# Two-layer decoder trunk with linear recurrence, latent attention and MLP

A Trainium2 kernel in raw Bass, and a series of changes to it. Each change is traced through the code, then its result is given.

The kernel runs two layers over 1074 token columns, each with a convolution and gated linear recurrence, an eight-head latent attention and an MLP in four groups. Weights stream through two `raw` buffers; the scalar engine makes high parts, the vector engine low parts, and the tensor engine forms each weight product in three passes, in one of two PSUM slots of three banks. Attention is a pipeline over 19 key and query pairs per head: scores rotate over banks 0 to 2, value products follow three pairs later into banks 5 to 7, and the maxima of the next head are computed alongside. Every engine runs its own instruction stream. They are ordered by named semaphores whose waits are offset in layer `L` by `L * PER[name]`, so the increments per layer must equal `PER`.

## The inputs

The reference program's inputs, by name, type and shape:

~~~text
x_prompt: float32 [1, 1024, 1024]
x_sample: float32 [1, 32, 1024]
cache_ckv: float32 [2, 1, 128, 256]
cache_kpe: float32 [2, 1, 128, 32]
state_lru_h: float32 [2, 1, 512]
state_conv: float32 [2, 1, 3, 512]
meta_tokens: float32 [16, 1024]
norm_mix_g: float32 [2, 1024]
w_in: float32 [2, 1024, 2080]
q_norm_g: float32 [2, 768]
w_uq: float32 [2, 768, 768]
kv_norm_g: float32 [2, 256]
w_ukv: float32 [2, 256, 1024]
conv_w: float32 [2, 4, 512]
conv_b: float32 [2, 512]
w_gate_a: float32 [2, 8, 64, 64]
b_gate_a: float32 [2, 512]
w_gate_x: float32 [2, 8, 64, 64]
b_gate_x: float32 [2, 512]
lru_lambda: float32 [2, 512]
attn_out_g: float32 [2, 512]
lru_out_g: float32 [2, 512]
w_out: float32 [2, 1024, 1024]
norm_mlp_g: float32 [2, 1024]
w_up: float32 [2, 1024, 4096]
w_down: float32 [2, 4096, 1024]
final_norm_g: float32 [1024]
~~~

## The kernel

This version passes the check below. Parts that the changes do not touch are left out, as marked.

~~~python
from contextlib import ExitStack
import numpy as np
import concourse.bass as bass
from concourse import mybir
F32 = mybir.dt.float32
F32R = mybir.dt.float32r
ALU = mybir.AluOpType
ACT = mybir.ActivationFunctionType
AX_X = mybir.AxisListType.X
P = 128
DM, SEQ, DEPTH, DEC, PAST = 1024, 1024, 2, 32, 128
NMETA, QL, KVL, ROPE, NOPE, NH, LRU, ATT, CW, DFF = 16, 768, 256, 32, 64, 8, 512, 512, 4, 4096
VD = 64
EPS = 1e-6
SM_SCALE = float((NOPE + ROPE) ** -0.5)
STREAM = NMETA + SEQ
TOK = STREAM + DEC
T = TOK + 2
CH = T // 3
KW = 1296
KCH = KW // 3
PAST_A, META2, OWN2 = TOK, TOK + PAST, TOK + PAST + NMETA
PAST_B, KEY_END = OWN2 + DEC, OWN2 + DEC + NMETA
SAMPLE_END = OWN2
LAST_KEYS, SAMPLE_KEYS = 8 * P, 9 * P
assert SAMPLE_KEYS == PAST_A + PAST - 48 and LAST_KEYS + 64 == PAST_A + NMETA and KEY_END == SAMPLE_KEYS + 112
GELU_C = float(np.sqrt(2.0 / np.pi))
B_XR, B_GR, B_CKV, B_KR = [0, 1, 2, 3], [4, 5, 7, 8], [10, 11], 13
B_GATE = [6, 9, 12, 15]
B_CQ = [14, 16, 17, 18, 19, 20]
B_UQ, B_UK, B_UV = 21, 27, 28
B_OY, B_OO, B_MLP = 29, 34, 38
GROUPS, GT = 4, 8
NB = B_MLP + GROUPS * 2 * GT
U_XR, U_GR, U_GATE, U_CKV = [0, 1, 2, 3], [4, 5, 8, 9], [6, 10, 14, 18], [12, 13]
U_KR, U_CQ = 16, [17, 20, 21, 22, 23, 24]
U_UQ, U_K, U_V = [25, 26, 27, 28, 29, 30], 31, 35
U_OY, U_OO, U_MLP = [45 + _c for _c in range(8)], 53, 61
NU = U_MLP + GROUPS * 2 * GT
SUM_MIX, SUM_KV, SUM_Y, SUM_Q, SUM_O, SUM_MLP = 1, 2, 3, 4, 5, 6
SUM_AT = {SUM_KV: U_CQ[1], SUM_Y: U_CQ[4], SUM_Q: U_UQ[1], SUM_O: U_OY[4], SUM_MLP: U_MLP}
def sum_at(n, layer):
    return (U_XR[0] if layer else U_XR[1]) if n == SUM_MIX else SUM_AT[n]
def slot_of(u):
    return u % 2 if u < U_V else (u + 1) % 2
READ = {U_KR: ("kr_ev", 1)}
# ... lines 47 to 63 left out
LAST_UNIT = {}
# ... lines 65 to 75 left out
OY_ORDER = [5, 6, 7, 0, 1, 2, 3, 4]
OY_TILES = [OY_ORDER[0:2], OY_ORDER[2:4], OY_ORDER[4:6], OY_ORDER[6:7], OY_ORDER[7:]]
# ... lines 78 to 81 left out
WCOLS = {b: 1024 for b in range(NB)}
# ... lines 83 to 87 left out
V_GMIX, V_QG, V_KVG, V_CW, V_CB, V_BA, V_BX, V_LAM, V_AG, V_LG, V_MG, V_GNEXT = 0, 8, 14, 16, 32, 36, 40, 44, 48, 52, 56, 64
NVEC = 72
Q_BANKS = [(0, 336), (336, 720), (720, TOK)]
def first_seen(t):
    return 0 if t == 0 else P * t - 48
def block_pair(t, bank):
    lo_, hi_ = Q_BANKS[bank][0], min(Q_BANKS[bank][1], STREAM)
    q0 = max(lo_, first_seen(t))
    return t, P * t, q0, hi_ - q0, "diag" if first_seen(t) >= lo_ else "whole"
LAST_PAIR = (8, LAST_KEYS, STREAM - 64, 64 + DEC, "last")
SAMPLE_PAIR = (9, SAMPLE_KEYS, STREAM, DEC, "sample")
PAIRS = ([block_pair(t, 0) for t in (0, 1, 2)] + [block_pair(t, 1) for t in (3, 0, 4, 1, 5, 2)]
         + [block_pair(6, 2), SAMPLE_PAIR] + [block_pair(t, 2) for t in (0, 7, 1, 2)] + [LAST_PAIR] + [block_pair(t, 2) for t in (3, 4, 5)])
NP = len(PAIRS)
LAG = 3
OUT_LAG = LAG + 1
MX_AT = list(range(2, 13))
MX_END = MX_AT[-1] + 1
INVERT_AT = 10
Y_AT = [3, 6, 9, 14]
DVE_CHAIN = 86
VTILES = [P * t for t in range(10)]
VW = 65 * NH
def group(q0):
    return max(b for b in range(3) if Q_BANKS[b][0] <= q0)
def o_place(q0):
    return 5 + group(q0), q0 - Q_BANKS[group(q0)][0]
FIRST = [min(i for i, x in enumerate(PAIRS) if group(x[2]) == g) for g in range(3)]
LAST = [max(i for i, x in enumerate(PAIRS) if group(x[2]) == g) for g in range(3)]
assert all(PAIRS[FIRST[g]][2:4] == (Q_BANKS[g][0], min(Q_BANKS[g][1], STREAM) - Q_BANKS[g][0]) for g in range(3))
assert PAIRS.index(SAMPLE_PAIR) < PAIRS.index(LAST_PAIR)
N_PART = 4
def diagonal(tile, part, c0, n):
    return [(0, P, c0, n - 64, tile, part), (64, P, c0 + n - 64, 64, tile, part + 1)]
def first_query(tile):
    return NMETA + P * tile
MAXES = [
# ... lines 125 to 137 left out
NMX = len(MAXES)
P_RING = 3
def p_kind(g):
    return PAIRS[g % NP][4]
def p_offset(i):
    return 48 if PAIRS[i][4] == "diag" and PAIRS[i][0] == 0 else 0
# ... lines 144 to 151 left out
RINGS = {"diag": P_RING, "whole": P_RING, "last": 1, "sample": 1}
BUF, P_BEFORE = [], []
# ... lines 154 to 158 left out
O_BANKS = [5, 6, 7]
BANK_FIRST = [FIRST[0], FIRST[1], FIRST[2]]
BANK_LAST = [LAST[0], LAST[1], LAST[2]]
def trunk(nc, xT, wst, vec, fgain, ropeC, ropeS, ident_in, past_ckv, past_kpe, h0, conv0,
          yT, ckv_out, kpe_out, h_out, conv_out, x_scr, sum_scr):
    ctx = ExitStack()
    with ctx:
        enter = ctx.enter_context
        TB, KB = T * 4, KW * 4
        total = 6 * 4096 + 8 * TB + 16 * TB + 8 * TB + 256 + 4 * TB + 2 * KB + KB + 2 * TB + TB
        base = -(-nc.sbuf_base // 32) * 32
        enter(nc.sbuf_tensor("arena", [P, (total + 64) // 4], F32))
# ... lines 171 to 176 left out
        def place(name, region, offset, cols, dt=F32):
            return nc.alloc_sbuf_tensor_at(name, [P, cols], dt, offset=regions[region] + offset, align_bytes=8)
        def tiles(name, region, first, n, dt=F32):
            return [place(f"{name}{i}", region, (first + i) * TB, T, dt) for i in range(n)]
        raw = [place(f"raw{i}", "W", i * 4096, 1024) for i in range(2)]
# ... lines 182 to 216 left out
        def p_tile(g):
            kind = p_kind(g)
            buf = pd[BUF[g]] if kind == "diag" else pn[BUF[g]] if kind == "whole" else pl if kind == "last" else ps_
            return buf[:, p_offset(g % NP):]
# ... lines 221 to 231 left out
        def sb(name, shape, dt=F32):
            return enter(nc.sbuf_tensor(name, shape, dt))
# ... lines 234 to 249 left out
        ps = enter(nc.psum_tensor("ps", [P, 8, 512], F32))
        PER = {}
        def sem(name, per_layer=0):
            s = enter(nc.semaphore(name))
            PER[name] = per_layer
            S[name] = s
        S = {}
        for name, per in (
# ... lines 258 to 268 left out
            ("y_sq", 4), ("y_sum", 3), ("y_n", 4), ("v_one", 1), ("v_ev", 10), ("kf", 4),
            ("kslot_hi", 2), ("kslot_lo", 2),
            ("slot1_set", 2), ("p_zero", 5), ("qn_hi", NH), ("q_hi", NH), ("k_hi", NH), ("q_lo", NH), ("s", NH * NP), ("p", NH * NP),
            ("pv", NH * NP), ("mxmm", NH * NMX), ("mxred", NH * NMX), ("mxc", NH), ("mxt", NH), ("mt_hi", NH), ("mt_lo", NH),
            ("aug", 32 * NH), ("aug_few", 32 * NH), ("o_ev", 3 * NH), ("s_ev", 3 * NH), ("sum_out", 16 * NH), ("sum_in", 16 * 4), ("inv", 4), ("inv_out", 16 * 4),
            ("inv_in", 16 * NH), ("o", 4), ("o_sq", 4), ("o_sum", 3), ("o_hi", 4), ("o_lo", 4),
            ("y_hi", 4), ("y_lo", 4), ("oy_ev", 8), ("oo_ev", 8), ("xm_hi", 8), ("xm_lo", 8), ("xm_sq", 8), ("xm_sum", 7),
            ("relu", GROUPS * GT), ("f_sq", GROUPS * GT), ("f_hi", GROUPS * GT), ("f_lo", GROUPS * GT), ("res_add", 8 + GROUPS * 8),
            ("yout", 8), ("y_st", 0),
        ):
            sem(name, per)
        block = enter(nc.Block())
        def col(c):
            return vecs[:, c:c + 1]
        def chunks(tile):
            return tile[:, 0:T].rearrange("p (c n) -> p c n", c=3)
        def slot(u):
            return ps[:, 3 * slot_of(u):3 * slot_of(u) + 3, 0:CH]
        SUM_END = 2 * 512
        def sum_rest(s):
            return ps[:, 3 * s + 2, CH:CH + T - SUM_END]
        def half(e):
            return slice(64 * e, 64 * e + 64)
        PE_ROWS, KEY_ROWS = [slice(64, 96), slice(0, 32)], [slice(64, 97), slice(0, 64)]
        SHIFT_ROW = [96, 32]
        MAX_ROWS, ALL_ROWS = [96, P], [97, P]
        def flat_sums(j):
            return sum_scr[2 * j:2 * j + 2, :].rearrange("a (r n) -> (a r) n", r=8)
        def slot_parts(h):
            j, e = h // 2, h % 2
            return (qs[e], qn[j], half(e)), (qs[e], ra[j], PE_ROWS[e]), (ks[e], kf[j], half(e))
        @block.sync
        def _(sp):
# ... lines 302 to 308 left out
            for L in range(DEPTH):
                def w(name, k):
                    assert k > 0, name
                    sp.wait_ge(S[name], L * PER[name] + k)
                def load(b):
                    w("w_lo", b)
                    sp.dma_start(raw[b % 2][:, :], wst[L * NB + b]).then_inc(S[f"raw{b % 2}"], 16)
# ... lines 316 to 330 left out
                sp.dma_start(sinT[:, :], ropeS).then_inc(S["table_in"], 16)
                with sp.Fori(2, 14) as i:
                    for n in (0, 1):
                        sp.wait_ge(S["w_lo"], L * NB + 2 * i + n)
                        sp.dma_start(raw[n][:, :], wst[L * NB + 2 * i + n]).then_inc(S[f"raw{n}"], 16)
                def turned(h):
                    src = qr[h // 4][32 * (h % 4):32 * (h % 4) + 32, :]
                    sp.dma_start(ra[h // 2][PE_ROWS[h % 2], :], src).then_inc(S[f"ra{h // 4}"], 16)
# ... lines 339 to 351 left out
                for h in range(NH + 1):
                    if h < NH:
# ... lines 354 to 358 left out
                        for part, rows in ((0, mth), (1, mtl)):
                            if part == 1:
                                w("mt_lo", h + 1)
                            q = qs[e][part][r, NMETA:STREAM].bitcast(F32).rearrange("a (t n) -> a t n", t=8)
                            sp.dma_start(q, rows[0:8, :].bitcast(F32)).then_inc(S["aug"], 16)
# ... lines 364 to 369 left out
                    if h >= 1:
                        k = h - 1
                        w("s_ev", 3 * (k + 1))
                        sp.dma_start(sum_scr[k:k + 1, :], srow[64 * (k % 2):64 * (k % 2) + 1, 0:TOK]).then_inc(S["sum_out"], 16)
                        if k % 2 == 1:
# ... lines 375 to 378 left out
                            sp.dma_start(comp[:, :], flat_sums(j)).then_inc(S["sum_in"], 16)
                with sp.Fori(16, NB // 2) as i:
                    for n in (0, 1):
                        sp.wait_ge(S["w_lo"], L * NB + 2 * i + n)
# ... lines 383 to 388 left out
        def _(pe):
            PASSES = (("h", "h"), ("h", "l"), ("l", "h"))
            for L in range(DEPTH):
                def w(name, k):
                    assert k > 0, name
                    pe.wait_ge(S[name], L * PER[name] + k)
                def take(u):
                    if u in U_XR[0:2]:
                        if L:
                            pe.wait_ge(S["res_add"], L * PER["res_add"] - 1 + u)
                        return
                    if u == U_XR[2] and L == 0:
# ... lines 401 to 406 left out
                def product(dst, u, b, woff, rhs_h, rhs_l, ready=None):
                    w("w_lo", b + 2)
                    take(u)
                    n = len(rhs_h)
                    for k in range(n):
                        if ready:
                            ready(k)
                        for i, (a, c) in enumerate(PASSES):
                            wt = (whi if a == "h" else wlo)[b % 2][:, woff + 128 * k:woff + 128 * k + 128]
                            r = (rhs_h if c == "h" else rhs_l)[k]
                            for q in range(3):
                                mm = nc.tensor.matmul(dst(q), wt, r(q), start=(k == 0 and i == 0), stop=(k == n - 1 and i == 2))
                    mm.then_inc(S["mm"], 1)
                def tok(tile):
                    return lambda q: tile[:, q * CH:(q + 1) * CH]
                def to_slot(u):
                    return lambda q: ps[:, 3 * slot_of(u) + q, 0:CH]
                def sum_of(n, tile):
                    if n == 1 and L == 0:
                        pe.wait_ge(S["const_in"], 48)
                    else:
                        pe.wait_ge(S["root"], L * PER["root"] + n - 1)
                    for q in range(2):
                        nc.tensor.matmul(ps[:, 6 + q, :], ones[:, :], tile[:, 512 * q:512 * q + 512], start=True, stop=True)
                    nc.tensor.matmul(sum_rest(slot_of(sum_at(n, L))), ones[:, :], tile[:, SUM_END:T], start=True, stop=True).then_inc(S["sum"], 1)
                XH, XL = [tok(t) for t in xgh], [tok(t) for t in xgl]
                def mix_sum():
                    pe.wait_ge(S["sq_sum"], L * 7 + 7)
                    sum_of(SUM_MIX, msq)
                def x_ready(k):
                    w("xg_lo", k + 1)
                def gates(c):
                    w("xc_lo", c + 1)
                    for k in range(2):
                        product(to_slot(U_GATE[c] + k), U_GATE[c] + k, B_GATE[c], 128 * k, [tok(xch)], [tok(xcl)])
# ... lines 442 to 459 left out
                def x_product(u, b):
                    product(to_slot(u), u, b, 0, XH, XL)
# ... lines 462 to 489 left out
                def max_bank(h, s):
                    return ((6, 7) if h == 0 else (3, 4))[s % 2]
                def max_step(h, s):
                    e = h % 2
                    rows = slice(0, MAX_ROWS[e])
                    if s >= 2:
                        w("mxred", h * NMX + s - 1)
                    if s == 0:
                        w("qn_hi", h + 1)
                        w("q_hi", h + 1)
                        w("k_hi", h + 1)
                        if h == 0:
                            w("kslot_hi", 1)
                            w("root", SUM_Q)
                        if h == 1:
                            w("v_ev", 10)
                            w("kslot_hi", 2)
                            w("slot1_set", 2)
                        if h >= 1:
                            w("mxt", h)
                            w("mt_lo", h)
                    for q0, k0, n, c0 in MAXES[s][0]:
                        mm = nc.tensor.matmul(ps[:, max_bank(h, s), c0:c0 + n], qs[e][0][rows, q0:q0 + P], ks[e][0][rows, k0:k0 + n],
                                              start=True, stop=True, skip_group_check=True)
                    mm.then_inc(S["mxmm"], 1)
                def max_rows(h):
                    w("mxc", h + 1)
                    nc.tensor.transpose(ps[:, max_bank(h, 0), 0:P], mx[:, :], ident[:, :]).then_inc(S["mxt"], 1)
                w("ckv_lo", 2)
                for j in range(4):
# ... lines 520 to 526 left out
                for t in range(10):
                    if t < 3:
                        w("kf", 3)
                    else:
                        w("v_ev", t - 2)
                    c0 = VTILES[t]
                    for k in range(2):
                        for i, (a, c) in enumerate((("h", "h"), ("h", "l"), ("l", "h"))):
                            mm = nc.tensor.matmul(ps[:, 3 + t % 3, :], (ckvh if a == "h" else ckvl)[k][:, c0:c0 + P],
                                                  (whi if c == "h" else wlo)[B_UV % 2][:, 512 * k:512 * k + 512],
                                                  start=(k == 0 and i == 0), stop=(k == 1 and i == 2))
                    mm.then_inc(S["mm"], 1)
                    if t + 6 < NMX:
                        max_step(0, t + 6)
                    if t == 5:
                        max_rows(0)
                w("kf", 4)
                w("kslot_lo", 1)
                for gi in range(NH * NP + LAG):
                    h, i = divmod(gi, NP)
                    e = h % 2
                    if gi >= LAG:
                        gk = gi - LAG
                        if gk == 0:
                            w("v_ev", 10)
                        hk, k = divmod(gk, NP)
                        kt, _, q0, n, _ = PAIRS[k]
                        bank, c0 = o_place(q0)
                        w("p", gk + 1)
                        if k in BANK_FIRST and hk >= 1:
                            n_out = 3 * (hk - 1) + BANK_FIRST.index(k) + 1
                            w("o_ev", n_out)
                            w("s_ev", n_out)
                        v0 = VW * kt + 65 * hk
                        mm = nc.tensor.matmul(ps[0:65, bank, c0:c0 + n], v[:, v0:v0 + 65], p_tile(gk)[:, 0:n],
                                              start=(k in FIRST), stop=(k in LAST))
                        mm.then_inc(S["pv"], 1)
                    if h < NH:
                        rows = slice(0, ALL_ROWS[e])
                        _, k0, q0, n, _ = PAIRS[i]
                        if i == 0:
                            w("aug", 32 * (h + 1))
                            w("aug_few", 32 * (h + 1))
                            w("q_lo", h + 1)
                            if h == 1:
                                w("kslot_lo", 2)
                        if gi >= 3:
                            w("p", gi - 2)
                        for j, (a, c) in enumerate(PASSES):
                            mm = nc.tensor.matmul(ps[:, gi % 3, 0:n], ks[e][0 if a == "h" else 1][rows, k0:k0 + P],
                                                  qs[e][0 if c == "h" else 1][rows, q0:q0 + n], start=(j == 0), stop=(j == 2))
                        mm.then_inc(S["s"], 1)
                    if h + 1 < NH:
                        if i in MX_AT:
                            max_step(h + 1, MX_AT.index(i))
                        if i == MX_END + 1:
                            max_rows(h + 1)
                for bi, ms in enumerate(OY_TILES):
                    for n, m in enumerate(ms):
                        i = OY_ORDER.index(m)
                        if i == 1:
                            w("o_ev", 3 * NH)
                            w("s_ev", 3 * NH)
                            w("mxt", NH)
                            w("mt_lo", NH)
                        product(to_slot(U_OY[i]), U_OY[i], B_OY + bi, 512 * n, [tok(t) for t in yh], [tok(t) for t in yl],
                                (lambda k: w("y_lo", k + 1)) if i == 0 else None)
                        if U_OY[i] == SUM_AT[SUM_O]:
                            w("o_sum", 3)
                            sum_of(SUM_O, osq)
                for m in range(8):
                    product(to_slot(U_OO + m), U_OO + m, B_OO + m // 2, 512 * (m % 2), [tok(t) for t in oh], [tok(t) for t in ol],
                            (lambda k: w("o_lo", k + 1)) if m == 0 else None)
                MH, ML = [tok(t) for t in xmh], [tok(t) for t in xml]
                FH, FL = [tok(t) for t in fh], [tok(t) for t in fl]
                def mlp_group(gg, first):
                    for k in range(2 * GT):
                        u, b = U_MLP + k, B_MLP + k
                        pe.wait_ge(S["w_lo"], L * NB + gg * (2 * GT) + (b + 2))
                        if k < 2 and first:
                            w("oo_ev", 7 + k)
                        elif k < 2:
                            pe.wait_ge(S["res_add"], L * PER["res_add"] + gg * 8 + (7 + k))
                        else:
                            name, j = ("relu", k - 1) if k < GT + 2 else ("res_add", 8 + k - 2 - GT + 1)
                            pe.wait_ge(S[name], L * PER[name] + gg * 8 + j)
                        rh, rl = (MH, ML) if k < GT else (FH, FL)
                        for kk in range(8):
                            if first and k == 0:
                                w("xm_lo", kk + 1)
                            if k == GT:
                                pe.wait_ge(S["f_lo"], L * PER["f_lo"] + gg * GT + (kk + 1))
                            for i, (a, c) in enumerate(PASSES):
                                wt = (whi if a == "h" else wlo)[b % 2][:, 128 * kk:128 * kk + 128]
                                for q in range(3):
                                    mm = nc.tensor.matmul(ps[:, 3 * slot_of(u) + q, 0:CH], wt, (rh if c == "h" else rl)[kk](q),
                                                          start=(kk == 0 and i == 0), stop=(kk == 7 and i == 2))
                        mm.then_inc(S["mm"], 1)
                        if first and k == 0:
                            w("xm_sum", 7)
                            sum_of(SUM_MLP, msq)
                for gg in range(GROUPS):
                    mlp_group(gg, gg == 0)
            pe.wait_ge(S["sq_sum"], DEPTH * 7 + 7)
            pe.wait_ge(S["res_add"], DEPTH * PER["res_add"])
            for q in range(3):
                mm = nc.tensor.matmul(ps[:, q, 0:CH], ones[:, :], msq[:, q * CH:(q + 1) * CH], start=True, stop=True)
            mm.then_inc(S["mm"], 1)
        @block.scalar
        def _(act):
            act.dma_start(vecs[:, :], vec[0]).then_inc(S["vec_in"], 16)
            act.wait_ge(S["vec_in"], 16)
            for m in range(8):
                act.wait_ge(S[f"x_load{m}"], 16)
                nc.scalar.activation(xgh[m][:, :], x[m], ACT.Copy, scale=col(V_GMIX + m)).then_inc(S["xg_hi"], 1)
                if m < 2:
                    act.wait_ge(S[f"raw{m}"], 16)
                    nc.scalar.activation(whi[m][:, :], raw[m][:, :], ACT.Copy).then_inc(S["w_hi"], 1)
# ... lines 645 to 648 left out
            for L in range(DEPTH):
                def w(name, k):
                    assert k > 0, name
                    act.wait_ge(S[name], L * PER[name] + k)
                def split(b):
                    w(f"raw{b % 2}", 16 * (b // 2 + 1))
                    w("mm", LAST_UNIT[b - 2] + 1)
                    n = WCOLS[b]
                    nc.scalar.activation(whi[b % 2][:, 0:n], raw[b % 2][:, 0:n], ACT.Copy).then_inc(S["w_hi"], 1)
                def root(n, dst, dim):
                    w("sum", n)
                    nc.scalar.activation(dst[:, 0:SUM_END].rearrange("p (c n) -> p c n", c=2), ps[:, 6:8, :], ACT.Sqrt, scale=1.0 / dim, bias=eps[:, 0:1])
                    nc.scalar.activation(dst[:, SUM_END:T], sum_rest(slot_of(sum_at(n, L))), ACT.Sqrt, scale=1.0 / dim, bias=eps[:, 0:1]).then_inc(S["root"], 1)
                def xc_hi(c):
                    w("conv", c + 1)
                    if c:
                        w("mm", U_GATE[c - 1] + 2)
                    nc.scalar.activation(xch[:, :], xc[c][:, :], ACT.Copy).then_inc(S["xc_hi"], 1)
# ... lines 667 to 679 left out
                    nc.scalar.activation(t3[:, :], t1[:, :], ACT.Sqrt).then_inc(S["root_t"], 1)
                def gelu_a(c):
                    w("gr_ev", c + 1)
                    w("lru_w", c + 1)
                    nc.scalar.activation(t2[:, :], g[c][:, :], ACT.Square).then_inc(S["g_sq"], 1)
                def gelu_b(c):
                    w("g_cube", c + 1)
                    nc.scalar.activation(t2[:, :], t2[:, :], ACT.Tanh, scale=GELU_C).then_inc(S["g_tanh"], 1)
                w("vec_in", 16)
                w("spw_abs", 1)
                nc.scalar.activation(spw[:, 4:8], spw[:, 0:4], ACT.Exp, scale=-1.0).then_inc(S["spw_exp"], 1)
                split(2)
                if L == 0:
                    w("xg_lo", 8)
                    nc.scalar.activation(chunks(xr[0][:, CW - 1:CW - 1 + T]), slot(U_XR[0]), ACT.Copy).then_inc(S["xr_raw"], 1)
                    split(3)
                root(SUM_MIX, rs, DM)
                if L:
                    split(3)
                split(4)
                xc_hi(0)
                w("sp2", 1)
                split(5)
                split(6)
                split(7)
                gate_r(0)
                split(8)
                gate_i(0)
                xc_hi(1)
                split(9)
                gelu_a(0)
                gelu_b(0)
                split(10)
                gate_r(1)
# ... lines 714 to 781 left out
                def queries_out(c):
                    w("mm", U_UQ[c] + 1)
                    w("cq_lo", 6)
                    nc.scalar.activation(chunks(qr[c]), slot(U_UQ[c]), ACT.Copy).then_inc(S["qr_raw"], 1)
# ... lines 786 to 794 left out
                def kslot_hi(e):
                    nc.scalar.activation(ks[e][0][KEY_ROWS[e], :], kpe[KEY_ROWS[e], :], ACT.Copy).then_inc(S["kslot_hi"], 1)
# ... lines 797 to 814 left out
                def shift_hi(h):
                    w("mxt", h + 1)
                    if h:
                        w("aug", 32 * h)
                        w("aug_few", 32 * h)
                    nc.scalar.activation(mth[0:10, :], ps[0:10, 6 if h == 0 else 3, 0:P], ACT.Copy, scale=-1.0).then_inc(S["mt_hi"], 1)
                def o_out(h, n):
                    w("pv", h * NP + BANK_LAST[n] + 1)
                    d, r = o[h // 2], half(h % 2)
                    q0, q1 = Q_BANKS[n]
                    nc.scalar.activation(d[r, q0:q1], ps[0:64, O_BANKS[n], 0:q1 - q0], ACT.Copy).then_inc(S["o_ev"], 1)
                w("v_one", 1)
                for t in range(10):
                    w("mm", U_V + t + 1)
                    dst = v[:, VW * t:VW * (t + 1)].rearrange("p (h d) -> p h d", h=NH)[:, :, 0:64]
                    nc.scalar.activation(dst, ps[:, 3 + t % 3, :].rearrange("p (h d) -> p h d", h=NH), ACT.Copy).then_inc(S["v_ev"], 1)
                    if t == 2:
                        w("qr", 2)
# ... lines 833 to 867 left out
                def o_high(j):
                    w("o", j + 1)
                    nc.scalar.activation(oh[j][:, :], o[j][:, :], ACT.Copy, scale=col(V_AG + j)).then_inc(S["o_hi"], 1)
                def o_square(j):
                    if j >= 2:
                        w("o_sum", j - 1)
                    nc.scalar.activation((osqt if j else osq)[:, :], o[j][:, :], ACT.Square).then_inc(S["o_sq"], 1)
# ... lines 875 to 886 left out
                for m in range(8):
# ... lines 888 to 893 left out
                    nc.scalar.activation((osq if m else msq)[:, :], x[m], ACT.Square).then_inc(S["xm_sq"], 1)
                def mlp_group(gg, first, last):
                    for k in range(2 * GT):
                        if not (last and L == DEPTH - 1 and k >= 2 * GT - 2):
                            b = B_MLP + k + 2
                            act.wait_ge(S["mm"], L * NU + gg * (2 * GT) + (U_MLP + k + 1))
                            act.wait_ge(S[f"raw{b % 2}"], L * PER["raw0"] + gg * (16 * GT) + 16 * (b // 2 + 1))
                            nc.scalar.activation(whi[b % 2][:, :], raw[b % 2][:, :], ACT.Copy).then_inc(S["w_hi"], 1)
                        if first and k == 0:
                            w("xm_sum", 7)
                            root(SUM_MLP, rs, DM)
                        if k < GT:
                            act.wait_ge(S["relu"], L * PER["relu"] + gg * GT + (k + 1))
                            nc.scalar.activation(msq[:, :], msq[:, :], ACT.Square).then_inc(S["f_sq"], 1)
                            act.wait_ge(S["f_sq"], L * PER["f_sq"] + gg * GT + (k + 1))
                            nc.scalar.activation(fh[k][:, :], msq[:, :], ACT.Copy).then_inc(S["f_hi"], 1)
                        elif last:
                            m = k - GT
                            w("res_add", GROUPS * 8 + m + 1)
                            if L < DEPTH - 1:
                                nc.scalar.activation(xgh[m][:, :], x[m], ACT.Copy, scale=col(V_GNEXT + m)).then_inc(S["xg_hi"], 1)
                            if m >= 2:
                                act.wait_ge(S["sq_sum"], L * 7 + 7 + (m - 1))
                            nc.scalar.activation((rs if m else msq)[:, :], x[m], ACT.Square).then_inc(S["sq"], 1)
                mlp_group(0, True, False)
                with act.Fori(1, GROUPS - 1) as gg:
                    mlp_group(gg, False, False)
                mlp_group(GROUPS - 1, False, True)
            act.wait_ge(S["mm"], DEPTH * NU + 1)
            act.wait_ge(S["sq_sum"], DEPTH * 7 + 7)
            nc.scalar.activation(chunks(rs), ps[:, 0:3, 0:CH], ACT.Sqrt, scale=1.0 / DM, bias=eps[:, 0:1]).then_inc(S["root"], 1)
        @block.vector
        def _(dve):
            V = nc.vector
# ... lines 928 to 943 left out
            for L in range(DEPTH):
                chain = [0]
                def w(name, k):
                    assert k > 0, name
                    dve.wait_ge(S[name], L * PER[name] + k)
                def link(ins):
                    chain[0] += 1
                    ins.then_inc(S["dve_chain"], 1)
                    w("dve_chain", chain[0])
                def split(b):
                    w("w_hi", b + 1)
                    n = WCOLS[b]
                    V.tensor_tensor(wlo[b % 2][:, 0:n], raw[b % 2][:, 0:n], whi[b % 2][:, 0:n].bitcast(F32), ALU.subtract).then_inc(S["w_lo"], 1)
                def rstd(dst, n):
                    w("root", n)
                    V.reciprocal(dst[:, :], dst[:, :]).then_inc(S["rstd"], 1)
                    w("rstd", n)
                def scaled(u, dst, by, name):
                    w("mm", u + 1)
                    V.tensor_tensor(chunks(dst), slot(u), chunks(by), ALU.mult).then_inc(S[name], 1)
# ... lines 964 to 989 left out
                def xc_lo(c):
                    w("xc_hi", c + 1)
                    lo(xcl[:, :], xc[c][:, :], xch[:, :], "xc_lo")
                def lru_a(c):
                    w("gate_t", c + 1)
                    link(V.tensor_scalar(t2[:, :], t1[:, :], 1.0, None, ALU.add))
                    link(V.reciprocal(t2[:, :], t2[:, :]))
# ... lines 997 to 1014 left out
                HALF_SWAP = list(range(16, 32)) + list(range(16))
# ... lines 1016 to 1124 left out
                def cq_low(c):
                    w("cq_hi", c + 1)
                    lo(cql[c][:, :], cq[c][:, :], cqh[c][:, :], "cq_lo", col(V_QG + c))
# ... lines 1128 to 1194 left out
                def kslot_hi(e):
                    V.tensor_copy(ks[e][0][KEY_ROWS[e], :], kpe[KEY_ROWS[e], :]).then_inc(S["kslot_hi"], 1)
                def max_bank(h, s):
                    return ((6, 7) if h == 0 else (3, 4))[s % 2]
                def reduce_max(h, s):
                    w("mxmm", h * NMX + s + 1)
                    for lo_, hi_, c0, n, tile, part in MAXES[s][1]:
                        ins = V.reduce_max(mxp[lo_:hi_, tile, part:part + 1], ps[lo_:hi_, max_bank(h, s), c0:c0 + n], AX_X)
                    ins.then_inc(S["mxred"], 1)
                def all_parts(h):
                    w("mxred", (h + 1) * NMX)
                    if h:
                        w("mxt", h)
                    V.reduce_max(mx[:, 0:10], mxp[:, :, :], AX_X).then_inc(S["mxc"], 1)
                def shift_lo(h):
                    w("mt_hi", h + 1)
                    V.scalar_tensor_tensor(out=mtl[0:10, :], in0=ps[0:10, 6 if h == 0 else 3, 0:P], scalar=-1.0, in1=mth[0:10, :].bitcast(F32),
                                           op0=ALU.mult, op1=ALU.subtract).then_inc(S["mt_lo"], 1)
                def sums_out(h, n):
                    w("pv", h * NP + BANK_LAST[n] + 1)
                    if h >= 2 and n == 0:
                        w("sum_out", 16 * h)
                    if h == 0 and n == 0:
                        w("kslot_lo", 2)
                    r = slice(64 * (h % 2), 64 * (h % 2) + 1)
                    q0, q1 = Q_BANKS[n]
                    V.tensor_copy(srow[r, q0:q1], ps[64:65, O_BANKS[n], 0:q1 - q0]).then_inc(S["s_ev"], 1)
                def invert(j):
                    w("sum_in", 16 * (j + 1))
                    V.reciprocal(comp[:, :], comp[:, :]).then_inc(S["inv"], 1)
                def divide(j):
                    w("inv_in", 32 * (j + 1))
                    w("o_ev", 3 * (2 * j + 2))
                    V.memset(o[j][:, TOK:T], 0.0)
                    V.tensor_tensor(o[j][:, 0:TOK], o[j][:, 0:TOK], rc[:, 0:TOK], ALU.mult).then_inc(S["o"], 1)
                def kslot_lo(e):
                    w("kslot_hi", e + 1)
                    lo(ks[e][1][KEY_ROWS[e], :], kpe[KEY_ROWS[e], :], ks[e][0][KEY_ROWS[e], :], "kslot_lo")
                load_q(0)
                load_k(0)
                for s in range(NMX):
                    reduce_max(0, s)
                    if s == 3:
                        kslot_lo(0)
                    if s == 7:
                        load_q(1)
# ... lines 1241 to 1243 left out
                for h in range(NH):
                    for i in range(NP):
                        if i == 0 and h + 1 < NH:
                            if h:
                                load_q(h + 1)
                            load_k(h + 1)
                            if h == 0:
                                kslot_hi(1)
                        if h == 0 and i == 15:
                            split(30)
                        for n_bank in range(3):
                            hb, ib = divmod(h * NP + i - OUT_LAG - BANK_LAST[n_bank], NP)
                            if ib == 0 and hb >= 0:
                                sums_out(hb, n_bank)
                        if h + 1 < NH:
                            if i in MX_AT:
                                reduce_max(h + 1, MX_AT.index(i))
                            if h == 0 and i == 4:
                                kslot_lo(1)
                            if i == MX_END:
                                all_parts(h + 1)
                                shift_lo(h + 1)
                        if h == NH - 1 and i in Y_AT:
                            c = Y_AT.index(i)
                            w("y_hi", c + 1)
                            lo(yl[c][:, :], g[c][:, :], yh[c][:, :], "y_lo", col(V_LG + c))
                        if h in (2, 4, 6) and i == INVERT_AT:
                            invert(h // 2 - 1)
                        if h in (3, 5, 7) and i == MX_END:
                            divide((h - 3) // 2)
                sums_out(NH - 1, 2)
                invert(3)
                def add_up(u, m, name):
                    w("mm", u + 1)
                    xm3 = x[m].rearrange("p (c n) -> p c n", c=3)
                    V.tensor_tensor(xm3, xm3, slot(u), ALU.add).then_inc(S[name], 1)
                def add_y(i):
                    w(f"x_in{OY_ORDER[i]}", 16)
# ... lines 1282 to 1306 left out
                for m in range(8):
                    if m == 0:
                        w("oy_ev", 8)
                        w("o_sum", 3)
                    scaled(U_OO + m, osqt, rs, "oo_ev")
                    w("oo_ev", m + 1)
                    V.tensor_tensor(x[m], x[m], osqt[:, :], ALU.add).then_inc(S["res_add"], 1)
                    if m % 2 == 1:
                        split(36 + m // 2)
                    w("xm_hi", m + 1)
                    lo(xml[m][:, :], x[m], xmh[m][:, :], "xm_lo", col(V_MG + m))
                def mlp_group(gg, first, last):
                    for k in range(2 * GT):
                        if not (last and L == DEPTH - 1 and k >= 2 * GT - 2):
                            b = B_MLP + k + 2
                            dve.wait_ge(S["w_hi"], L * NB + gg * (2 * GT) + (b + 1))
                            V.tensor_tensor(wlo[b % 2][:, :], raw[b % 2][:, :], whi[b % 2][:, :].bitcast(F32), ALU.subtract).then_inc(S["w_lo"], 1)
                        if first and k == 0:
                            rstd(rs, SUM_MLP)
                        u = U_MLP + k
                        dve.wait_ge(S["mm"], L * NU + gg * (2 * GT) + (u + 1))
                        if k < GT:
                            V.scalar_tensor_tensor(out=chunks(msq), in0=slot(u), scalar=0.0, in1=chunks(rs), op0=ALU.max, op1=ALU.mult)\
                                .then_inc(S["relu"], 1)
                            dve.wait_ge(S["f_hi"], L * PER["f_hi"] + gg * GT + (k + 1))
                            V.tensor_tensor(fl[k][:, :], msq[:, :], fh[k][:, :].bitcast(F32), ALU.subtract).then_inc(S["f_lo"], 1)
                            dve.wait_ge(S["f_lo"], L * PER["f_lo"] + gg * GT + (k + 1))
                        else:
                            m = k - GT
                            if k == GT:
                                dve.wait_ge(S["res_add"], L * PER["res_add"] + gg * 8 + 8)
                            xm3 = x[m].rearrange("p (c n) -> p c n", c=3)
                            V.tensor_tensor(xm3, xm3, slot(u), ALU.add).then_inc(S["res_add"], 1)
                            if last and L < DEPTH - 1:
                                dve.wait_ge(S["xg_hi"], L * 8 + 8 + (m + 1))
                                lo(xgl[m][:, :], x[m], xgh[m][:, :], "xg_lo", col(V_GNEXT + m))
                mlp_group(0, True, False)
                with dve.Fori(1, GROUPS - 1) as gg:
                    mlp_group(gg, False, False)
                mlp_group(GROUPS - 1, False, True)
                assert chain[0] == DVE_CHAIN, chain
            dve.wait_ge(S["root"], DEPTH * 6 + 1)
# ... lines 1349 to 1356 left out
        def _(pool):
            G = nc.gpsimd
            def save_x(m):
                pool.dma_start(x_scr[m], x[m]).then_inc(S["x_out"], 16)
            for L in range(DEPTH):
                def w(name, k):
                    assert k > 0, name
                    pool.wait_ge(S[name], L * PER[name] + k)
# ... lines 1365 to 1380 left out
                def cq_add(m):
                    add(sqa[:, :], sqt[:, :], "cq_sq", "cq_sum", m)
                def y_add(m):
                    add(t3[:, :], t4[:, 0:T], "y_sq", "y_sum", m)
# ... lines 1385 to 1431 left out
                def few_shifts(h):
                    e = h % 2
                    w("mt_lo", h + 1)
                    q = q_both[e][SHIFT_ROW[e]:SHIFT_ROW[e] + 1, :].bitcast(F32).rearrange("a (h n) -> a h n", h=2)
                    m = mt[:, :].bitcast(F32).rearrange("t (h n) -> t h n", h=2)
                    pool.dma_start(q[:, :, 0:NMETA], m[8:9, :, 0:NMETA]).then_inc(S["aug_few"], 16)
                    pool.dma_start(q[:, :, STREAM:TOK], m[9:10, :, P - DEC:P]).then_inc(S["aug_few"], 16)
                def store_inverse(j):
                    w("inv", j + 1)
                    pool.dma_start(flat_sums(j), comp[:, :]).then_inc(S["inv_out"], 16)
# ... lines 1442 to 1457 left out
                for m in range(8):
                    w("res_add", GROUPS * 8 + m + 1)
                    if L < DEPTH - 1:
                        save_x(m)
# ... lines 1462 to 1469 left out
_OUTS = [("yT", (8, P, T)), ("ckv_out", (DEPTH, 2, P, TOK)), ("kpe_out", (DEPTH, ROPE, TOK)), ("h_out", (DEPTH, P, 4, 2)),
         ("conv_out", (DEPTH, P, 4, 2, CW - 1))]
def kernel(**inputs):
    import concourse.bacc as _bacc
    from concourse.bass_utils import run_bass_kernel_spmd as _run
    a = {k: np.asarray(v) for k, v in inputs.items()}
    f32 = np.float32
    tokens = np.concatenate([a["meta_tokens"], a["x_prompt"][0], a["x_sample"][0], np.zeros((2, DM), f32)], 0)
    arrays = {"xT": np.ascontiguousarray(tokens.T).reshape(8, P, T)}
    def block(w):
        k, m = w.shape
        return w.reshape(k // P, P, m).transpose(1, 0, 2).reshape(P, -1)
    wst = np.zeros((DEPTH * NB, P, 1024), f32)
    s0, s1, s2, s3 = QL, QL + KVL, QL + KVL + ROPE, QL + KVL + ROPE + LRU
    for l in range(DEPTH):
        def put(b, w):
            wst[l * NB + b, :, 0:w.shape[1]] = w
# ... lines 1487 to 1515 left out
        up, down = a["w_up"][l], a["w_down"][l]
        for q in range(GROUPS):
            for k in range(GT):
                f = GT * q + k
# ... lines 1520 to 1522 left out
    def cols(v):
        return v.reshape(-1, P).T
# ... lines 1525 to 1537 left out
    arrays["ropeC"] = np.tile(np.concatenate([cos, cos], 0), (4, 1))
    arrays["ropeS"] = np.tile(np.concatenate([-sin, sin], 0), (4, 1))
# ... lines 1540 to 1543 left out
    arrays["conv0"] = np.ascontiguousarray(a["state_conv"][:, 0].reshape(DEPTH, CW - 1, 4, P).transpose(0, 3, 2, 1))
    nc = _bacc.Bacc("TRN2", target_bir_lowering=False, num_devices=1)
    args = [nc.dram_tensor(f"in_{n}", v.shape, F32, kind="ExternalInput").ap() for n, v in arrays.items()]
    args += [nc.dram_tensor(f"out_{n}", s, F32, kind="ExternalOutput").ap() for n, s in _OUTS]
    args += [nc.dram_tensor("x_scratch", (8, P, T), F32, kind="Internal").ap(), nc.dram_tensor("sum_scratch", (NH, TOK), F32, kind="Internal").ap()]
# ... lines 1549 to 1560 left out
~~~

## The check

Each version is built for the chip and then run in the instruction-level simulator with its race detector on. The run must end, and the outputs must be finite and agree with the reference within bounds. A version can fail by a data race (a PSUM bank conflict among them), a semaphore race, a deadlock, NaN or inf, wrong values, a read of memory that it has not written, or a refusal by the build. The simulator fills memory that was never written with NaN and refuses most reads of bytes that still belong to an earlier tile.

## Change 1, to the kernel above

~~~diff
--- before.py
+++ after.py
@@ -1263,6 +1263,8 @@
                             if i == MX_END:
                                 all_parts(h + 1)
                                 shift_lo(h + 1)
+                                if h == 0:
+                                    kslot_lo(1)
                         if h == NH - 1 and i in Y_AT:
                             c = Y_AT.index(i)
                             w("y_hi", c + 1)
~~~

The change adds a second call of `kslot_lo(1)` on the vector engine, after `shift_lo(1)` during head 0, and keeps the call at `i == 4`. Two things are to be checked: whether head 1's score matmuls are ordered after every write of `ks[1][1]`, and whether the increments of `kslot_lo` per layer agree with its `PER` entry, on which layer 1's waits rest.

At head 1's `i == 0` the tensor engine waits `w("kslot_lo", 2)`. `kslot_lo(0)` at `s == 3` and the call at `i == 4` already make 2, and `aug` hangs on `mt_lo` from `shift_lo(1)`, which precedes the new call. None of these waits covers the new call's write of `ks[1][1]`.

`PER["kslot_lo"]` is 2, while a layer now counts 3. Layer 1's `w("kslot_lo", 1)` asks for 2 + 1 = 3, which layer 0 has already left behind.

The new call's own input breaks earlier. It reads `kpe[KEY_ROWS[1], :]`, rows 0 to 63. `sums_out(0, 0)` waits `w("kslot_lo", 2)` before writing `srow`; `ks[1]` must last through head 7, so the storage that `srow` takes over is `kpe`'s. With `BANK_LAST[0]` = 2 and `OUT_LAG` = 4, row 0 is written at `i == 6`, and again by `sums_out(0, 1)` at `i == 12`. At `i == 13` the call reads `kpe` where softmax sums now lie, while head 1 still needs its `aug` transfers.

Verdict: it reads memory that it has not written, or goes out of bounds.

Result: the version read memory that it had not written, or went out of bounds.

~~~text
RuntimeError: Attempt to read data for sbuf tensor kpe_86 (id: 44) accessed memory that's potentially conflicting with
  - srow_147 (line 178, 
~~~

## Change 2, to the kernel above

~~~diff
--- before.py
+++ after.py
@@ -1214,8 +1214,6 @@
                     w("pv", h * NP + BANK_LAST[n] + 1)
                     if h >= 2 and n == 0:
                         w("sum_out", 16 * h)
-                    if h == 0 and n == 0:
-                        w("kslot_lo", 2)
                     r = slice(64 * (h % 2), 64 * (h % 2) + 1)
                     q0, q1 = Q_BANKS[n]
                     V.tensor_copy(srow[r, q0:q1], ps[64:65, O_BANKS[n], 0:q1 - q0]).then_inc(S["s_ev"], 1)
@@ -1258,8 +1256,6 @@
                         if h + 1 < NH:
                             if i in MX_AT:
                                 reduce_max(h + 1, MX_AT.index(i))
-                            if h == 0 and i == 4:
-                                kslot_lo(1)
                             if i == MX_END:
                                 all_parts(h + 1)
                                 shift_lo(h + 1)
~~~

The change removes both the vector engine's call of `kslot_lo(1)` during head 0 and the wait on `kslot_lo` in `sums_out`. Two things are to be checked: whether the `KEY_ROWS[1]` rows of `ks[1][1]` hold their low parts when head 1's score matmuls read them, and whether the tensor engine's remaining `w("kslot_lo", 2)` can be met in each layer.

The rows `KEY_ROWS[1]`, 0 to 63, of `ks[1][1]` were filled by `lo(ks[e][1][KEY_ROWS[e], :], ...)` with `e` = 1, which is no longer called. Head 1's pass `("l", "h")` takes rows 0 to 127 of that tile, so it would read rows without their low parts. The tensor engine's `w("kslot_lo", 2)` stands before that matmul, so the wait is reached first.

Layer 0 has one increment left, from `kslot_lo(0)` at `s == 3`, so the count is 1 against 2. The tensor engine parks at `gi` = 19, having raised `s` 19 times and `mxmm` 22 times, 11 for each of heads 0 and 1.

The vector engine now passes `sums_out(0, 0)` and `sums_out(0, 1)`, then at `i == 2` of head 1 reaches `reduce_max(2, 0)`, which waits for `mxmm` 23. That count belongs to `max_step(2, 0)` at `gi` = 21, behind the parked wait. The next call that raises `kslot_lo` is layer 1's `kslot_lo(0)`, behind this `reduce_max`. The circle is closed; `s_ev` stays at 2 of the 3 that the sync engine needs.

Verdict: it deadlocks.

Result: the version deadlocked.

~~~text
DeadlockException: Deadlock detected!
simulate(): machine quiescent with 17 timeline(s) still parked — deadlock:
  core 0 I-17961: parked on SemWait { wait: SyncWait { sync_type: semaphore, id: 196, ant_name: Some("s"), wait_mode: sem_ge_imm, wait_value: Some(20), wait_reg: None }, receive_overhead_ns: 4 }
  core 0 I-20903: parked on SemWait { wait: SyncWait { sync_type: semaphore, id: 199, ant_name: Some("mxmm"), wait_mode: sem_ge_imm, wait_value: Some(23), wait_reg: None }, receive_overhead_ns: 7 }
  core 0 I-20904: parked on DeviceAcquire { device: Engine { engine: DVE, component: WAIT_STAGE }, role: OTHER, parts: DeviceParts { mask: 65535, mode: 0 } }
  core 0 I-20905: parked on DeviceAcquire { device: Engine { engine: DVE, component: WAIT_STAGE }, role: OTHER, parts: DeviceParts { mask: 65535, mode: 0 } }
[cut]
~~~

## Change 3, to the kernel above

~~~diff
--- before.py
+++ after.py
@@ -547,8 +547,6 @@
                     e = h % 2
                     if gi >= LAG:
                         gk = gi - LAG
-                        if gk == 0:
-                            w("v_ev", 10)
                         hk, k = divmod(gk, NP)
                         kt, _, q0, n, _ = PAIRS[k]
                         bank, c0 = o_place(q0)
@@ -581,14 +579,13 @@
                             max_step(h + 1, MX_AT.index(i))
                         if i == MX_END + 1:
                             max_rows(h + 1)
+                w("o_ev", 3 * NH)
+                w("s_ev", 3 * NH)
+                w("mxt", NH)
+                w("mt_lo", NH)
                 for bi, ms in enumerate(OY_TILES):
                     for n, m in enumerate(ms):
                         i = OY_ORDER.index(m)
-                        if i == 1:
-                            w("o_ev", 3 * NH)
-                            w("s_ev", 3 * NH)
-                            w("mxt", NH)
-                            w("mt_lo", NH)
                         product(to_slot(U_OY[i]), U_OY[i], B_OY + bi, 512 * n, [tok(t) for t in yh], [tok(t) for t in yl],
                                 (lambda k: w("y_lo", k + 1)) if i == 0 else None)
                         if U_OY[i] == SUM_AT[SUM_O]:
@@ -603,9 +600,7 @@
                     for k in range(2 * GT):
                         u, b = U_MLP + k, B_MLP + k
                         pe.wait_ge(S["w_lo"], L * NB + gg * (2 * GT) + (b + 2))
-                        if k < 2 and first:
-                            w("oo_ev", 7 + k)
-                        elif k < 2:
+                        if k < 2:
                             pe.wait_ge(S["res_add"], L * PER["res_add"] + gg * 8 + (7 + k))
                         else:
                             name, j = ("relu", k - 1) if k < GT + 2 else ("res_add", 8 + k - 2 - GT + 1)
@@ -625,8 +620,9 @@
                         if first and k == 0:
                             w("xm_sum", 7)
                             sum_of(SUM_MLP, msq)
-                for gg in range(GROUPS):
-                    mlp_group(gg, gg == 0)
+                mlp_group(0, True)
+                with pe.Fori(1, GROUPS) as gg:
+                    mlp_group(gg, False)
             pe.wait_ge(S["sq_sum"], DEPTH * 7 + 7)
             pe.wait_ge(S["res_add"], DEPTH * PER["res_add"])
             for q in range(3):
@@ -692,10 +688,8 @@
                 if L == 0:
                     w("xg_lo", 8)
                     nc.scalar.activation(chunks(xr[0][:, CW - 1:CW - 1 + T]), slot(U_XR[0]), ACT.Copy).then_inc(S["xr_raw"], 1)
-                    split(3)
                 root(SUM_MIX, rs, DM)
-                if L:
-                    split(3)
+                split(3)
                 split(4)
                 xc_hi(0)
                 w("sp2", 1)
~~~

The change drops a `v_ev` wait, hoists four waits above the `OY_TILES` loop, uses `res_add` for the first MLP units, loops later groups with `pe.Fori`, and moves layer 0's `split(3)` behind `root(SUM_MIX)`. Two things are to be checked: whether `v_ev` reaches 10 before the first `pv` matmul, and whether layer 0's `root(SUM_MIX)` can complete before `split(3)`.

The first `pv` matmul has `gk` = 0, so it is issued at `gi` = `LAG` = 3. `MX_AT[0]` is 2, so at `gi` = 2 the same stream runs `max_step(1, 0)`, whose `if h == 1:` branch waits `w("v_ev", 10)`. All ten copies into `v` are therefore complete first, in each layer.

`root(SUM_MIX, rs, DM)` waits for `sum` 1. `sum_at` ties layer 0's sum to `U_XR[1]`, unit 1, from block 1; its product waits for `w_lo` 3, blocks 0 and 1: the count runs one ahead of the blocks, since layer 1's last product waits for 102 + 48 + 55 = 205 and there are 204 blocks. `split(2)` still stands ahead of `root`. Block 3 is first needed by unit 3, which waits for `w_lo` 5. The root does not depend on `split(3)`.

The hoisted `o_ev` and `s_ev` counts of 24 rest on `pv` up to 152, all issued above; `mxt` and `mt_lo` 8 belong to head 7's maxima. `res_add` `m + 1` follows `w("oo_ev", m + 1)` and precedes `xm_lo` `m + 1` in the vector stream, and unit 61's product already awaits `xm_lo` up to 8. `pe.Fori(1, GROUPS)` makes trips 1 to 3 with the same `gg` terms and 16 `mm` each.

Verdict: it passes the check.

Result: the version passed the check.
